# A change to a kernel

A Trainium2 kernel in raw Bass. Each change is traced through the code before it is run; then its result is given, and at the end why.

## The inputs

From the reference program:

~~~python
D_MODEL = 2048
BATCH = 1
SEQ = 512
DEPTH = 2
DEC_BATCH = 8
DEC_SEQ = 16
PAST_LEN = 128
CHUNK = 64
N_A_LAYERS = DEPTH // 2
N_B_LAYERS = DEPTH - N_A_LAYERS
MIX_WIDTH = (3 * D_MODEL) // 4
MEM_WIDTH = D_MODEL // 4
MEM_HEADS = 4
MEM_HEAD_DIM = MEM_WIDTH // MEM_HEADS
N_MEM = 256
SSM_GROUP = 16
SSM_GROUPS = MIX_WIDTH // SSM_GROUP
SSM_STATE = 64
SB_HEAD_DIM = 128
SB_HEADS = MIX_WIDTH // SB_HEAD_DIM
SB_BLOCK = 128
IN_WIDTH = 2 * MIX_WIDTH + 2 * MEM_WIDTH
OUT_WIDTH = MIX_WIDTH + MEM_WIDTH
EPS = 1e-6
DT_MIN = 1e-3
DT_MAX = 1e-1
kernel_name = 'yoco_s5_stickbreaking_stream_step'
~~~

The reference program's inputs, by name, type and shape:

~~~text
x_prompt: float32 [1, 512, 2048]
x_sample: float32 [8, 16, 2048]
cache_k: float32 [8, 128, 12, 128]
cache_v: float32 [8, 128, 12, 128]
cache_mem_k: float32 [2, 8, 256, 4, 128]
cache_mem_v: float32 [2, 8, 256, 4, 128]
state_ssm: float32 [1, 8, 96, 64, 2]
mem_prompt: float32 [1, 256, 2048]
w_in_a: float32 [1, 2048, 4096]
w_out_a: float32 [1, 2048, 2048]
g_pre_a: float32 [1, 2048]
g_post_a: float32 [1, 2048]
ssm_lam_re: float32 [1, 96, 64]
ssm_lam_im: float32 [1, 96, 64]
ssm_log_dt: float32 [1, 96]
ssm_b_re: float32 [1, 96, 64, 16]
ssm_b_im: float32 [1, 96, 64, 16]
ssm_c_re: float32 [1, 96, 16, 64]
ssm_c_im: float32 [1, 96, 16, 64]
ssm_d: float32 [1, 96, 16]
w_glu: float32 [1, 1536, 1536]
b_glu: float32 [1, 1536]
g_kv: float32 [2048]
w_kv: float32 [2048, 3072]
w_in_b: float32 [1, 2048, 4096]
w_out_b: float32 [1, 2048, 2048]
g_pre_b: float32 [1, 2048]
g_post_b: float32 [1, 2048]
w_mem_k: float32 [2, 2048, 512]
w_mem_v: float32 [2, 2048, 512]
~~~

## The kernel

This version passes the check below. Parts that the changes do not touch are left out, as marked.

~~~python
from contextlib import ExitStack
import math
import concourse.bass as bass
from concourse import mybir
F32 = mybir.dt.float32
F32R = mybir.dt.float32r
I32 = mybir.dt.int32
ALU = mybir.AluOpType
ACT = mybir.ActivationFunctionType
AX = mybir.AxisListType
ds = bass.ds
P = 128
D = 2048
KT = D // P
SEQ, NB, DSEQ, PAST = 512, 8, 16, 128
NT = SEQ // P + 1
TOK = NT * P
HALF = TOK // 2
MIX, MEMW = 1536, 512
MIXB = MIX // P
NBLK = (2 * MIX + 2 * MEMW) // P
MH, NM = 4, 256
# ... lines 23 to 27 left out
STEPS = 8
NC = TOK // STEPS
PC = SEQ // STEPS
JB = 8
# ... lines 32 to 55 left out
def build(nc, io, out, scr):
    with ExitStack() as ctx:
# ... lines 58 to 62 left out
        XH, XL = sb("XH", [P, KT, TOK], F32R), sb("XL", [P, KT, TOK], F32R)
        RAW = sb("RAW", [P, 2, 1024])
        WH, WL = sb("WH", [P, RING, 1024], F32R), sb("WL", [P, RING, 1024], F32R)
        EST = sb("EST", [P, 2, TOK])
# ... lines 67 to 70 left out
        FN = 20640
        FA = sb("FA", [P, FN])
        PS = ctx.enter_context(nc.psum_tensor("PS", [P, 8, 512], F32))
        def place(shapes, at=0):
            views = []
            for shape in shapes:
                n = int(math.prod(shape))
                v = FA[:, at:at + n]
                names = "abcde"[:len(shape)]
                if len(shape) > 1:
                    v = v.rearrange("p (" + " ".join(names) + ") -> p " + " ".join(names),
                                    **{names[k]: shape[k] for k in range(len(shape))})
                views.append(v)
                at += n
            assert at <= FN, at
            return views
# ... lines 87 to 91 left out
        at = 0
        for name, w, kts, cw, gcol, chunks, upc in (
# ... lines 94 to 100 left out
            phases[name] = Phase(name, w, upc, kts, cw, gcol, at)
            phases[name].chunks = chunks
            at += chunks * upc
        UNITS = at
# ... lines 105 to 164 left out
        s_xt, s_xh, s_xl = sem("rows_turned"), sem("turned_high"), sem("turned_low")
# ... lines 166 to 172 left out
        ROW, JUNK, ROW_ = place([(2, D), (D,), (2, D)])
        OUTROW, GB, JUNK2, ss4, RES_ = place([(NT, D), (D,), (RW,), (2, NT, 4), (D,)], at=2 * D)
        ROWS_IN = [ROW[:, 0], ROW[:, 1], ROW_[:, 0], ROW_[:, 1]]
        RES = [ROW[:, 0], ROW[:, 1], RES_]
        (U, CR, SR, CTH, W, FS, FO, KDS, BVT, TZ, HPZ, PW, PB, BR, BV, TMP, CP, BB, DT, KA, DTS) = place(
            [(2 * JB, NC), (2, P), (2 * P,), (384,), (2, JB, NC), (2, NB + 1, JB), (2 * P,), (JB, P), (2 * JB * P,),
             (2 * JB, P), (2, 2, JB, NC), (NPW, 2, PAIRS), (NPW, 2, JB), (2, JB, GH), (2, JB, STEPS, GH),
             (JB * (STEPS + 1) * GH,), (2, JB, STEPS + 1, GH), (2, JB, 2, GH), (G,), (6, 2, JB), (2 * JB,)])
        def x_rows(t):
            if t < NT - 1:
                return io["x_prompt"][0, P * t:P * t + P, :].rearrange("(c s) d -> s c d", s=STEPS)
            return io["x_sample"].rearrange("b (k s) d -> s (b k) d", s=STEPS)
# ... lines 185 to 209 left out
        def ssm_params(dve, mine):
# ... lines 211 to 213 left out
            dve.tensor_copy(PRD[0:G, :].rearrange("g (t h) -> g t h", h=GH),
                            DRW[0:G, :].unsqueeze(1).broadcast_to([G, STEPS, GH])).then_inc(s_parE, 1)
# ... lines 216 to 273 left out
        def complex_product(eng, mine, dst, a, b, t, ready=None):
            tt = eng.tensor_tensor
            mine(tt(dst[0], a[0], b[0], ALU.mult))
            mine(tt(t, a[1], b[1], ALU.mult))
            mine.wait()
            mine(tt(dst[0], dst[0], t, ALU.subtract))
            mine.wait()
            mine(tt(dst[1], a[0], b[1], ALU.mult))
            mine(tt(t, a[1], b[0], ALU.mult))
            mine.wait()
            if ready is not None:
                tt(dst[1], dst[1], t, ALU.add).then_inc(ready, 1)
                return
            mine(tt(dst[1], dst[1], t, ALU.add))
# ... lines 288 to 305 left out
        def ssm_pool(pool, mine, i):
# ... lines 307 to 322 left out
            full = [P, JB, STEPS, GH]
            b = tuple(BR[:, k, :, :].unsqueeze(2).broadcast_to(full) for k in range(2))
            qa = tuple(PB[:, 9:17, k, :].rearrange("p s j -> p j s").unsqueeze(3).broadcast_to(full) for k in range(2))
            t = TMP[:, 0:JB * STEPS * GH].rearrange("p (j s h) -> p j s h", j=JB, s=STEPS)
# ... lines 327 to 330 left out
            full = [P, JB, STEPS + 1, GH]
            c = tuple(CTH[:, k * P:(k + 1) * P].rearrange("p (j h) -> p j h", h=GH).unsqueeze(2).broadcast_to(full) for k in range(2))
            a = tuple(PB[:, 0:9, k, :].rearrange("p s j -> p j s").unsqueeze(3).broadcast_to(full) for k in range(2))
            t = TMP[:].rearrange("p (j s h) -> p j s h", j=JB, s=STEPS + 1)
# ... lines 335 to 415 left out
        def ssm_act(act, mine, i):
# ... lines 417 to 423 left out
            def second():
# ... lines 425 to 427 left out
                for q in range(2):
                    r = slice(q * ST, q * ST + ST)
                    ins = act.activation(BB[r, :, :, q, :], BV[r, :, :, STEPS - 1, :], ACT.Copy)
# ... lines 431 to 434 left out
                src = scr["in_a"][ds(i * 2, 2)].rearrange("m (g h) (s c) -> s h (m g) c", h=GH, s=STEPS)
                for s in range(STEPS):
# ... lines 437 to 440 left out
            def copy_v():
                for part in range(2):
# ... lines 443 to 445 left out
                    for j in range(4):
                        for q in range(2):
                            r = slice(q * ST, q * ST + ST)
# ... lines 449 to 451 left out
            def lags():
# ... lines 453 to 459 left out
                dst = scr["lags"].rearrange("(x j q) h m -> x (q h) j m", j=JB, q=2)[ds(i, 1)].rearrange("o a j m -> (o a) j m")
                act.dma_start(dst, KDS[0:32]).then_inc(s_kst, 16)
            def spread_lags():
# ... lines 463 to 465 left out
                src = scr["lags"].rearrange("(x g) h m -> x h g m", g=2 * JB)[ds(i, 1)].rearrange("o h g m -> (o h) g m")
                for s in range(STEPS):
                    act.dma_start(TZ[s * GH:s * GH + GH, :, s * GH:P], src[:, :, 0:P - s * GH]).then_inc(s_tz, 16)
            def late():
# ... lines 470 to 474 left out
                dst = out["ssm_sample"][0].rearrange("b (x j q) p r -> x b j (q p r)", q=2, j=JB)[ds(i, 1)].rearrange("o b j f -> (o b) j f")
                act.dma_start(dst, FO[0:64, :]).then_inc(s_fst, 16)
                dst = out["ssm_prompt"][0, 0].rearrange("(x j q) p r -> x j (q p r)", q=2, j=JB)[ds(i, 1)].rearrange("o j f -> (o j) f")
                act.dma_start(dst, FO[64:72, :]).then_inc(s_fst, 16)
                act.wait_ge(s_ye, i * 3 + 6)
                dst = scr["y"].rearrange("(x g) h (t c) -> x t h g c", g=2 * JB, t=STEPS)[ds(i, 1)].rearrange("o t h g c -> (o t) h g c")
                for t in range(STEPS):
                    act.dma_start(dst[t], YS[t * GH:t * GH + GH, :, :]).then_inc(s_yst, 16)
            return [early, second, None, copy_v, lags, spread_lags, None, None, late]
        def ssm_dve(dve, mine, i):
# ... lines 485 to 517 left out
            def fourth():
# ... lines 519 to 538 left out
                for q in range(2):
                    r = slice(q * ST, q * ST + ST)
# ... lines 541 to 546 left out
                dve.wait_ge(s_fT, i + 1)
                for k in range(2):
                    dve.tensor_copy(FS[:, k, 0:NB, :], sample[:, k, :, :, 1].rearrange("p j b -> p b j"))
                mine(dve.tensor_copy(FS[:, :, NB, :], W[:, :, :, PC - 1]))
                mine.wait()
                dve.wait_ge(s_u, i * 128 + 128)
                dve.tensor_tensor(YS, U[:], DTS[:].unsqueeze(2).broadcast_to([P, 2 * JB, NC]), ALU.mult).then_inc(s_fs, 1)
                dve.wait_ge(s_fs, i + 1)
            def late():
                for x, n in ((0, 6), (1, 6), (2, 4)):
                    dve.wait_ge(s_y, i * 3 + 4 + x)
                    o = YS[:, 6 * x:6 * x + n, :]
# ... lines 559 to 565 stand in the diff
        STEPS_M = [(4, "K", 0), (6, "S", 0), (8, "S", 1), (9, "P", 0), (10, "A", 0), (12, "S", 2), (13, "P", 1), (14, "A", 1),
                   (16, "S", 3), (17, "P", 2), (18, "A", 2), (19, "K", 1), (20, "K", 2), (21, "P", 3), (22, "s", 0),
                   (22, "A", 3), (23, "s", 1), (23, "K", 3), (24, "s", 2), (24, "K", 4), (25, "s", 3), (25, "K", 5),
                   (26, "s", 4), (26, "K", 6), (27, "s", 5), (27, "K", 7), (28, "s", 6), (28, "K", 8), (29, "s", 7),
                   (30, "T", 4), (33, "P", 4), (34, "V", 0), (34, "V", 1), (34, "V", 2), (35, "V", 3), (35, "V", 4),
                   (35, "V", 5), (35, "V", 6), (35, "V", 7)]
        TURNS = [(k, t) for _, k, t in STEPS_M if k in "KP" or (k, t) == ("s", NB - 1)]
        TURN = {x: n for n, x in enumerate(TURNS)}
        ROWS = [("K", 0, 0), ("V", -1, 1)] + [("K", b, (b + 1) % 3) for b in range(1, NB + 1)] + \
# ... lines 575 to 581 stand in the diff
        mm = {n: sem(f"mem_{n}") for n in PER_LAYER}
        def layer_wait(eng, l, name, count):
            eng.wait_ge(mm[name], l * PER_LAYER[name] + count)
        SRC = ("in_a", "in_b")
        DST = ("out_a", "out_b")
        def natural(v):
            return v.rearrange("p (c s) -> p s c", s=STEPS)
        def by_step(v):
            return v.rearrange("p (s c) -> p s c", s=STEPS)
        def stream_cols(v, b):
            return v[:, DSEQ * b:DSEQ * b + DSEQ]
        def mem_copied(eng, l, x):
            layer_wait(eng, l, "high_copied", TURN[x] + 1)
            layer_wait(eng, l, "low_copied", TURN[x] + 1)
        def mem_pe(pe, l, place_):
            for kind, t in [(k, t) for q, k, t in STEPS_M if q == place_]:
                if kind in "KP":
# ... lines 599 to 601 left out
                    if n and TURNS[n - 1][0] == "P":
                        layer_wait(pe, l, "gated", TURNS[n - 1][1] + 1)
                    if kind == "K":
                        layer_wait(pe, l, f"rows{SLOT['K', t]}", 16 * NTH["K", t])
                        src = KVS_[:, SLOT["K", t]]
                        tiles = [[src[:, mt, h * P:h * P + P] for h in range(MH)] for mt in range(2)]
                    else:
                        layer_wait(pe, l, "probs", t + 1)
                        tiles = [[MPR[:, h, mt * P:mt * P + P] for h in range(MH)] for mt in range(2)]
                    for mt in range(2):
                        for h in range(MH):
                            ins = pe.transpose(PS[:, 6 + mt, h * P:h * P + P], tiles[mt][h], ident[:])
                    ins.then_inc(mm["turned"], 1)
                elif kind == "S":
                    mem_copied(pe, l, ("K", 0))
                    if t == 0:
                        layer_wait(pe, l, "q_loaded", 16)
                        layer_wait(pe, 0, "q_ordered", 1)
                    else:
                        layer_wait(pe, l, "exps", t)
                    for h in range(MH):
                        ins = pe.matmul(PS[:, 4 + h // 2, (h % 2) * NM:(h % 2 + 1) * NM], MQ[:, h, P * t:P * t + P],
                                        KTM(0)[:, h, :], start=(h % 2 == 0), stop=True, skip_group_check=True)
                    ins.then_inc(mm["scores"], 1)
                elif kind == "s":
                    mem_copied(pe, l, ("K", t + 1))
                    if t == 0:
                        layer_wait(pe, l, "exps", 4)
                    for mt in range(2):
                        for h in range(MH):
                            ins = pe.matmul(stream_cols(PS[:, 4 + mt, h * P:h * P + P], t), KTM(t + 1)[:, h, mt * P:mt * P + P],
                                            stream_cols(MQ[:, h, SEQ:TOK], t), start=(t == 0 and h == 0), stop=True,
                                            skip_group_check=True)
                    if t == NB - 1:
                        ins.then_inc(mm["turned"], 1)
                elif kind == "T":
                    mem_copied(pe, l, ("s", NB - 1))
                    for mt in range(2):
                        for h in range(MH):
                            ins = pe.transpose(PS[:, 4 + h // 2, (h % 2) * NM + mt * P:(h % 2) * NM + mt * P + P], MPT[:, mt, h, :], ident[:])
                    ins.then_inc(mm["scores"], 1)
                elif kind == "A":
                    mem_copied(pe, l, ("P", t))
                    layer_wait(pe, l, "rows1", 16)
                    for h in range(MH):
                        for mt in range(2):
                            ins = pe.matmul(PS[:, 6, h * P:h * P + P], KVS_[:, 1, mt, h * P:h * P + P], MPT[:, mt, h, :],
                                            start=(h == 0 and mt == 0), stop=(mt == 1), skip_group_check=True)
                    ins.then_inc(mm["values"], 1)
                else:
                    mem_copied(pe, l, ("P", NT - 1))
                    layer_wait(pe, l, f"rows{SLOT['V', t]}", 16 * NTH["V", t])
                    for h in range(MH):
                        for mt in range(2):
                            ins = pe.matmul(stream_cols(PS[:, 6, h * P:h * P + P], t), KVS_[:, SLOT["V", t], mt, h * P:h * P + P],
# ... lines 657 to 682 stand in the diff
            def exps(t):
                layer_wait(act, l, "negmax", t + 1)
# ... lines 685 to 691 stand in the diff
                ins.then_inc(mm["exps"], 1)
            for kind, t in [(k, t) for q, k, t in STEPS_M if q // 4 == unit]:
# ... lines 694 to 703 stand in the diff
                elif kind == "s" and t == NB - 1:
                    layer_wait(act, l, "values", NT - 1)
                    act.activation(MPT[:, 0, :, :], tile_of_banks(4), ACT.Copy).then_inc(mm["high_copied"], 1)
                elif kind == "T" or (kind, t) == ("S", 0):
                    exps(t)
        def mem_dve(dve, mine, l, unit):
            def maxima(t):
                layer_wait(dve, l, "scores", t + 1)
                mine(dve.tensor_reduce(sm[:, t % 2, 0, :], PS[:, 4:6, :].rearrange("p b (h m) -> p (b h) m", h=2), AX.X, ALU.max))
                mine.wait()
                dve.tensor_scalar(sm[:, t % 2, 1, :], sm[:, t % 2, 0, :], -SCALE, None, ALU.mult).then_inc(mm["negmax"], 1)
            def probs(t):
                layer_wait(dve, l, "exps", t + 1)
                mine(dve.reciprocal(sm[:, t % 2, 3, :], sm[:, t % 2, 2, :]))
# ... lines 718 to 733 stand in the diff
                elif kind == "s" and t == NB - 1:
                    layer_wait(dve, l, "values", NT - 1)
                    dve.tensor_copy(MPT[:, 1, :, :], tile_of_banks(5)).then_inc(mm["low_copied"], 1)
                elif kind == "T" or (kind, t) == ("S", 0):
                    maxima(t)
                    probs(t)
                elif kind == "A":
                    layer_wait(dve, l, "values", t + 1)
                    gated(t)
                    if t < NT - 2:
                        probs(t + 1)
                elif (kind, t) == ("V", NB - 1):
                    layer_wait(dve, l, "value_stream", NB)
                    gated(NT - 1)
# ... lines 748 to 760 stand in the diff
                if slot >= 3:
                    last = [("s", NB - 1, 0)]
                for k, x, _ in last:
                    if (k, x) in TURN:
                        layer_wait(pool, l, "turned", TURN[k, x] + 1)
                    elif x < 0:
                        layer_wait(pool, l, "values", NT - 1)
                    else:
                        layer_wait(pool, l, "value_stream", x + 1)
                if kind == "K":
                    src = out["mem_k_prompt"][l, 0] if b == 0 else io["cache_mem_k"][l, b - 1]
                else:
                    src = out["mem_v_prompt"][l, 0] if b < 0 else io["cache_mem_v"][l, b]
                pool.dma_start(KVS_[:, slot], src.rearrange("(t p) h d -> p t (h d)", p=P)).then_inc(mm[f"rows{slot}"], 16)
        s_fh, s_fl, s_gel = sem("fill_high"), sem("fill_low"), sem("gelu_done")
        s_gt, s_gs, s_gm = [sem(f"gate_loaded{k}") for k in range(2)], sem("gate_sigmoid"), sem("gate_multiplied")
        s_gd, s_gd1, s_gd2, s_gsq, s_gq = (sem(f"b_gate_{n}") for n in ("once", "sigmoid", "twice", "quarter", "quarter_used"))
        s_am, s_gb_ld = [sem(f"branch_loaded{k}") for k in range(3)], sem("gate_block_loaded")
        SG, GT, GS = place([(2, TOK), (2, TOK), (2, TOK)])
        GB1, = place([(TOK,)], at=FN - KT * TOK - TOK)
        F_Y, F_A, F_B = 0, MIXB, MIXB + KT
        ORDER_A = list(range(MIXB, KT)) + list(range(MIXB))
        ORDER_B = [0, 1, 2, 3, 4, 5, 8, 9, 10, 11, 6, 7, 12, 13, 14, 15]
        def branch(k):
            return AM[:, k, :] if k < MIXB else MQ[:, k - MIXB, :]
        def fill_views(first, k):
            xh, xl, e = XH[:, k, :], XL[:, k, :], branch(k)
            if first == F_A and k < MIXB:
                xh, xl, e = natural(xh), natural(xl), by_step(e)
# ... lines 790 to 800 left out
        KVS, = place([(NT, RW)])
        s_kvst = [sem(f"kv_stored{t}") for t in range(NT)]
        KR, VR, KTB, QR, QT, TP, SP_, WT, SUM1, SUM0, OS = place(
            [(13, P), (13, P), (13, P), (TOK,), (TOK,), (3, 512), (3, 512), (3, 512), (2 * P,), (3 * P,), (TOK,)])
# ... lines 805 to 810 left out
        def sb_pe(pe, i, r):
# ... lines 812 to 819 left out
            def scores():
# ... lines 821 to 824 left out
                pe.matmul(PS[:, 5, 3 * P:], KTB[:, 4, :], QT[:, SEQ:TOK], start=False, stop=False, skip_group_check=True)
# ... lines 826 to 843 left out
            def values():
# ... lines 845 to 853 left out
                for b in range(NB):
                    c = slice(DSEQ * b, DSEQ * (b + 1))
# ... lines 856 to 863 left out
        def sb_pool(pool, mine, i):
            for r in range(2):
                h = i * 2 + r
                loop_wait(pool, s_kt, h * 4 + 4)
                for name, dst, s in (("k", KR, s_kr), ("v", VR, s_vr)):
                    if name == "v":
                        loop_wait(pool, s_o, h * 2 + 2)
                    hd = (slice(None), slice(None), ds(h, 1))
                    a = out[f"{name}_prompt"][0].rearrange("(t p) h d -> h p t d", p=P)[ds(h, 1)].rearrange("o p t d -> (o p) t d")
                    pool.dma_start(dst[:, 0:4, :], a).then_inc(s, 16)
                    a = out[f"{name}_sample"].rearrange("b i h d -> h (b i) d")[ds(h, 1)].rearrange("o p d -> (o p) d")
                    pool.dma_start(dst[:, 4, :], a).then_inc(s, 16)
                    a = io[f"cache_{name}"].rearrange("b p h d -> h p b d")[ds(h, 1)].rearrange("o p b d -> (o p) b d")
                    pool.dma_start(dst[:, 5:13, :], a).then_inc(s, 16)
# ... lines 878 to 887 left out
        def sb_act(act, i, r):
            h = i * 2 + r
            def turn():
# ... lines 891 to 893 left out
                act.dma_start(QR[:], scr["in_b"][ds(h, 1)].rearrange("o p n -> (o p) n")).then_inc(s_q, 16)
# ... lines 895 to 913 left out
            def output():
# ... lines 915 to 918 left out
                act.activation(OS[:, SEQ:TOK], PS[:, 4, 0:P], ACT.Copy).then_inc(s_oe, 1)
                act.wait_ge(s_oe, h * 2 + 4)
                act.dma_start(scr["out_b"][ds(h, 1)].rearrange("o p n -> (o p) n"), OS[:]).then_inc(s_ost, 16)
# ... lines 922 to 970 left out
        def unit_stationary(pe, ph, U, k, n, between=None):
# ... lines 972 to 974 left out
            for q in range(4):
# ... lines 976 to 980 left out
                for kt in range(ph.kts):
                    last = k == ph.upc - 1 and kt == ph.kts - 1
                    x = (slice(None), k * ph.kts + kt, slice(h * HALF, h * HALF + HALF))
                    w = (slice(None), kt, slice(m * P, m * P + P))
# ... lines 985 to 1000 left out
                    xh, xl = XH[:, k * ph.kts + kt, P * t:P * t + P], XL[:, k * ph.kts + kt, P * t:P * t + P]
                    first, last = k == 0 and kt == 0, k == ph.upc - 1 and kt == ph.kts - 1
                    pe.matmul(PS[:, t, :], xh, wh[:, kt, :], start=first, stop=False)
                    pe.matmul(PS[:, t, :], xh, wl[:, kt, :], start=False, stop=False)
                    ins = pe.matmul(PS[:, t, :], xl, wh[:, kt, :], start=False, stop=last)
                if t == tiles - 1:
                    ins.then_inc(s_wu, 1)
                elif k == ph.upc - 1:
                    ins.then_inc(s_bank[ph.name], 1)
        def bank_full(eng, ph, n, q, banks):
            if q == banks - 1:
                eng.wait_ge(s_wu, ph.upc * n + ph.first + ph.upc)
# ... lines 1013 to 1024 stand in the diff
                ins.then_inc(s_xt, 1)
        def turned_view(v, r, kg):
            v = v[:, 4 * kg:4 * kg + 4, :]
            if r < 2:
                return v[:, :, P * r:P * r + P]
            if r < 7:
                return v.rearrange("p k (s c) -> p k s c", s=STEPS)[:, :, :, 16 * (r - 2):16 * (r - 2) + 16]
            return v[:, :, P * (r - 7):P * (r - 7) + P]
        def bank_view(r, x):
            v = PS[:, turn_bank(x), :].rearrange("p (k m) -> p k m", k=4)
            return v if r < 2 or r >= 7 else v.rearrange("p k (s c) -> p k s c", s=STEPS)
        def turned_high(act, r):
            for kg in range(4):
                x = 4 * r + kg
                act.wait_ge(s_xt, x + 1)
                act.activation(turned_view(XH, r, kg), bank_view(r, x), ACT.Copy).then_inc(s_xh, 1)
        def turned_low(dve, r):
            for kg in range(4):
                x = 4 * r + kg
                dve.wait_ge(s_xh, x + 1)
                dve.tensor_tensor(turned_view(XL, r, kg), bank_view(r, x), turned_view(XH, r, kg).bitcast(F32),
                                  ALU.subtract).then_inc(s_xl, 1)
# ... lines 1047 to 1052 left out
            act.activation(junk, src, ACT.Square, accum_out=ss[:, col:col + 1]).then_inc(s_sq, 1)
        s_yout = sem("y_rows_stored")
        def inverse_rms(pool, order, k, summed, count):
            pool.wait_ge(summed, count)
            a = slice(k, k + 1)
            order(pool.tensor_scalar(rstd[:, a], ss[:, a], 1.0 / D, EPS, ALU.mult, ALU.add))
            order.wait()
            pool.tensor_tensor(rstd[:, a], rstd[:, a], nhalf[:, 0:1], ALU.pow).then_inc(s_rs, 1)
        @block.tensor
        def _(pe):
            pe.wait_ge(s_memset, 1)
            pe.wait_ge(s_memd, 32)
# ... lines 1065 to 1070 stand in the diff
            pe.wait_ge(s_vec, 1)
            for j, (src, n) in enumerate(((PRM[0:48, 0, :], 48), (PRM[0:48, 1, :], 48), (PRM[0:48, 2, :], 48), (PRD[0:G, :], G))):
                ins = pe.transpose(PS[:, 7, 64 + 48 * j:64 + 48 * j + n], src, ident[0:n, 0:n])
            ins.then_inc(s_parT, 1)
            ph = phases["mem"]
            pe.wait_ge(s_xl, 8)
            for n in range(4):
                for k in range(ph.upc):
                    unit_moving(pe, ph, ph.first + 8 * n + k, k, n, 2)
            pe.wait_ge(s_pw, 1)
            for t in range(NT):
                pe.wait_ge(s_row, t + 1)
                turn_rows(pe, t + 2, ROWS_IN[(t + 2) % 4])
            ph = phases["in_a"]
            pe.wait_ge(s_xl, 28)
# ... lines 1086 to 1092 left out
            def chunks_with_memory(ph, l):
                for n in range(13, 16):
                    for k in range(ph.upc):
                        at = ((n - 13) * 3 + k) * 4
                        unit_stationary(pe, ph, ph.upc * n + ph.first + k, k, n, (lambda q: mem_pe(pe, l, at + q)) if k < 3 else None)
# ... lines 1098 to 1102 left out
            pe.wait_ge(s_fl, F_Y + MIXB)
# ... lines 1104 to 1118 left out
            pe.wait_ge(s_xl, 48)
# ... lines 1120 to 1124 left out
                first, second = sb_pe(pe, i, 0), sb_pe(pe, i, 1)
                plan = {0: [first[0]], 1: [first[1]], 3: [first[2]], 4: [first[3], second[0]], 5: [second[1]], 7: [second[2]]}
                for x in range(8):
                    for f in plan.get(x, ()):
                        f()
                    n = i * 2 + 1 + x // 4
                    unit_stationary(pe, ph, (i * 2 + 1 + x // 4) * 4 + ph.first + x % 4, x % 4, n)
                second[3]()
            pe.wait_ge(s_oe, 26)
            chunks_with_memory(ph, 1)
            pe.wait_ge(s_ev["in_b"], 64)
            row_chunks(phases["out_b"], (F_B, ORDER_B))
# ... lines 1137 to 1146 stand in the diff
            ph = phases["mem"]
            for n in range(4):
                for k in range(ph.upc):
                    ahead(split_high, act, ph, ph.first + ph.upc * n + k, k)
                for t in range(2):
                    if n:
                        act.wait_ge(s_st["mem"][t], 16 * n)
                    stage_out(act, ph, n, t, 2, EST[:, t, 0:RW], 0, None, RW)
                    act.wait_ge(s_ev["mem"], 2 * n + t + 1)
                    dst = out["mem_k_prompt" if n % 2 == 0 else "mem_v_prompt"][n // 2, 0].rearrange("m h d -> m (h d)")
                    act.dma_start(dst[P * t:P * t + P, :], EST[:, t, 0:RW]).then_inc(s_st["mem"][t], 16)
                if n < 2:
# ... lines 1159 to 1165 left out
            for t in range(NT):
                turned_high(act, t + 2)
# ... lines 1168 to 1171 left out
            def store_blocks(name, n, col, q):
# ... lines 1173 to 1179 left out
                if h == 1:
                    act.wait_ge(s_ev[name], n * 4 + q + 1)
                    dst = scr[name][ds(col * 2 + m, 1)].rearrange("o p n -> (o p) n") if not isinstance(col, int) \
                        else scr[name][col * 2 + m]
                    act.dma_start(dst, EST[:, m, :]).then_inc(s_st[name][m], 16)
# ... lines 1185 to 1190 left out
                for q in range(4):
                    store_blocks(name, n, col, q)
            for t in range(2):
                act.wait_ge(s_st["mem"][t], 64)
            chunk("in_a", 0, 0)
            with act.Fori(0, BATCHES) as i:
                aux = ssm_act(act, mine, i)
                chunk("in_a", i * 2 + 1, i + 1, aux[0:4])
                chunk("in_a", i * 2 + 2, i + 10, aux[4:8])
                aux[8]()
            ph = phases["in_a"]
            for n in range(13, 16):
# ... lines 1203 to 1212 stand in the diff
                            act.activation(AM[:, kb, :], AM[:, kb, :], ACT.Gelu_apprx_tanh).then_inc(s_gel, 1)
                    if n == 15 and k:
                        act.wait_ge(s_wu, U)
                        for kb in range(4 * k - 4, 4 * k):
                            act.wait_ge(s_gel, kb + 1)
                            fill_high(act, F_Y, kb)
                for q in range(4):
                    store_blocks("in_a", n, n - 6, q)
            ph = phases["glu"]
            for n in range(ph.chunks):
                for k in range(ph.upc):
                    ahead(split_high, act, ph, ph.upc * n + ph.first + k, k)
                    if n == 0 and k == 0:
                        layer_wait(act, 0, "gated", NT)
                        act.wait_ge(s_wu, ph.first)
                        for kb in range(MIXB, KT):
# ... lines 1229 to 1234 left out
                    if k < 2:
# ... lines 1236 to 1239 left out
                        act.activation(GS[:, k, :], GT[:, k, :], ACT.Sigmoid).then_inc(s_gs, 1)
                for q in range(4):
# ... lines 1242 to 1245 left out
                    act.activation(SG[:, m, h * HALF:h * HALF + HALF], PS[:, q, 0:HALF], ACT.Sigmoid,
                                   bias=vec[:, 48 + 2 * n + m:49 + 2 * n + m]).then_inc(s_ev["glu"], 1)
            for kb in range(9, MIXB):
# ... lines 1249 to 1266 left out
            for t in range(NT):
                turned_high(act, 7 + t)
# ... lines 1269 to 1271 left out
            def kv_chunk(n, name, col):
# ... lines 1273 to 1279 left out
                for t in range(NT):
                    act.wait_ge(s_ev["kv"], n * NT + t + 1)
                    dst = out[f"{name}_prompt"][0].rearrange("l h d -> l (h d)")[P * t:P * t + P] if t < NT - 1 else \
                        out[f"{name}_sample"].rearrange("b i h d -> (b i) (h d)")
                    act.dma_start(dst[:, ds(col, RW)], KVS[:, t, :]).then_inc(s_kvst[t], 16)
# ... lines 1285 to 1290 left out
            chunk("in_b", 0, 0)
            with act.Fori(0, BATCHES) as i:
                first, second = sb_act(act, i, 0), sb_act(act, i, 1)
                def between():
                    first[3]()
                    second[0]()
                chunk("in_b", i * 2 + 1, i + 1, [first[0], first[1], None, first[2]])
                chunk("in_b", i * 2 + 2, i + 10, [between, second[1], None, second[2]])
                second[3]()
            ph = phases["in_b"]
            GATE_BLOCKS = [0, 1, 8, 9, 10, 11]
            def load_gate(j):
# ... lines 1303 to 1318 stand in the diff
                            act.wait_ge(s_gd2, j + 1)
                            if j < 5:
                                load_gate(j + 1)
                    if n == 15 and k:
                        act.wait_ge(s_wu, U)
                        for x in ORDER_B[0:4] if k == 1 else ORDER_B[4:6] if k == 2 else ORDER_B[6:10]:
                            fill_high(act, F_B, x)
                for q in range(4):
                    m, h = q // 2, slice(q % 2 * HALF, q % 2 * HALF + HALF)
                    bank_full(act, ph, n, q, 4)
                    if n > 13:
                        act.wait_ge(s_gq, 4 * (n - 14) + q + 1)
                    act.activation(EST[:, m, h], PS[:, q, 0:HALF], ACT.Sigmoid).then_inc(s_gsq, 1)
            act.wait_ge(s_gq, 12)
            layer_wait(act, 1, "gated", NT)
            act.wait_ge(s_wu, phases["out_b"].first)
            for x in ORDER_B[10:]:
                fill_high(act, F_B, x)
            out_rows_squared(1)
# ... lines 1338 to 1347 stand in the diff
            def row_normalised(t):
                dve.wait_ge(s_rs, t + 1)
                row = ROWS_IN[(t + 2) % 4]
                dve.tensor_scalar(row, row, rstd[:, t:t + 1], None, ALU.mult).then_inc(s_row, 1)
            ph = phases["mem"]
            for n in range(4):
                for k in range(ph.upc):
                    ahead(split_low, dve, ph, ph.first + ph.upc * n + k, k)
                if n == 0:
                    ssm_params3(dve, mine)
                if n == 2:
                    for t in range(NT - 1):
                        row_normalised(t)
            for t in range(NT):
                turned_low(dve, t + 2)
# ... lines 1363 to 1370 left out
            chunk(ph, 0)
            with dve.Fori(0, BATCHES) as i:
                mine.enter(i, DVE_SSM)
                aux = ssm_dve(dve, mine, i)
                chunk(ph, i * 2 + 1, aux[0:4])
                chunk(ph, i * 2 + 2, aux[4:8])
                aux[8]()
                mine.leave(BATCHES)
            for n in range(13, 16):
                for k in range(ph.upc):
                    ahead(split_low, dve, ph, ph.upc * n + ph.first + k, k)
                    if n == 13 and k == 0:
# ... lines 1383 to 1388 stand in the diff
            ph = phases["glu"]
            for n in range(ph.chunks):
                for k in range(ph.upc):
                    ahead(split_low, dve, ph, ph.upc * n + ph.first + k, k)
                    if n == 0 and k == 0:
                        for x in range(4):
                            fill_low(dve, F_A, x, ORDER_A[x])
                    if n == ph.chunks - 1 and k:
                        for kb in range(3 * k - 3, 3 * k):
                            fill_low(dve, F_A, 4 + kb, kb)
                for m in range(2):
                    kb = 2 * n + m
# ... lines 1401 to 1407 left out
            for kb in range(9, MIXB):
                fill_low(dve, F_A, 4 + kb, kb)
            def out_rows(l):
                ph = phases[DST[l]]
                for n in range(ph.chunks):
# ... lines 1413 to 1416 left out
                    for t in range(NT):
                        dve.wait_ge(s_osq[l], NT * n + t + 1)
                        c = slice(n * RW, n * RW + RW)
# ... lines 1420 to 1434 left out
            for t in range(NT):
                dve.wait_ge(s_rs, 10 + t + 1)
                dve.tensor_scalar(RES[t % 3], OUTROW[:, t, :], rstd[:, 10 + t:11 + t], None, ALU.mult).then_inc(s_row, 1)
                turned_low(dve, 7 + t)
# ... lines 1439 to 1443 left out
            chunk(ph, 5)
            ph = phases["in_b"]
            chunk(ph, 0)
            with dve.Fori(0, BATCHES) as i:
                mine.enter(i, 6)
                chunk(ph, i * 2 + 1, [None, sb_dve(dve, mine, i, 0)])
                chunk(ph, i * 2 + 2, [None, sb_dve(dve, mine, i, 1)])
                mine.leave(BATCHES)
            for n in range(13, 16):
                for k in range(ph.upc):
                    ahead(split_low, dve, ph, ph.upc * n + ph.first + k, k)
                    if n == 13 and k == 0:
# ... lines 1456 to 1462 stand in the diff
                        if 0 <= j < 6:
                            kb = (0, 1, 8, 9, 10, 11)[j]
                            dve.wait_ge(s_gb_ld, 16 * (j + 1))
                            dve.tensor_tensor(AM[:, kb, :], AM[:, kb, :], GB1[:], ALU.mult).then_inc(s_gd, 1)
                            dve.wait_ge(s_gd1, j + 1)
                            dve.wait_ge(s_gd, j + 1)
                            dve.tensor_tensor(AM[:, kb, :], AM[:, kb, :], GB1[:], ALU.mult).then_inc(s_gd2, 1)
                    if n == 15 and k:
                        for x in range(4) if k == 1 else range(4, 6) if k == 2 else range(6, 10):
                            fill_low(dve, F_B, x, ORDER_B[x])
                for q in range(4):
                    m, h, kb = q // 2, slice(q % 2 * HALF, q % 2 * HALF + HALF), 2 * (n - 12) + q // 2
# ... lines 1475 to 1478 left out
            for x in range(10, KT):
# ... lines 1480 to 1484 left out
        def _(pool):
# ... lines 1486 to 1530 left out
            def load_y():
                y = scr["y"].rearrange("(k g) h n -> k (g h) n", k=MIXB)
# ... lines 1533 to 1535 left out
            layer_wait(pool, 0, "gated", NT)
            for m in range(2):
                pool.wait_ge(s_st["in_a"][m], 256)
            for kb in range(MIXB):
                if kb >= 2:
                    pool.wait_ge(s_gm, kb - 1)
                pool.dma_start(GT[:, kb % 2, :], scr["in_a"][MIXB + kb]).then_inc(s_gt[kb % 2], 16)
# ... lines 1543 to 1548 left out
            for t in range(NT):
                pool.wait_ge(s_x1, t + 1)
                pool.dma_start(scr["x1"][P * t:P * t + P, :], OUTROW[:, t, :]).then_inc(s_x1st, 16)
# ... lines 1552 to 1565 left out
            def load_heads():
                for k in range(2):
                    pool.dma_start(AM[:, 6 * k:6 * k + 6, :], scr["out_b"][6 * k:6 * k + 6].rearrange("k p n -> p k n")).then_inc(s_am[k], 16)
            mem_pool(pool, 1, load_heads)
            pool.wait_ge(s_fl, F_B + KT)
            pool.dma_start(GB[:], io["g_post_b"].broadcast_to([P, D])).then_inc(s_gb, 16)
            for t in range(3):
                v = NT + t
                pool.dma_start(RES[v % 3], scr["x1"][P * t:P * t + P, :]).then_inc(s_resd[v % 3], 16)
            for t in range(NT):
                inverse_rms(pool, mine, 15 + t, s_osum, NT + t + 1)
            for t in range(NT):
                pool.wait_ge(s_x1, NT + t + 1)
                if t + 3 < NT:
                    v = NT + t
                    pool.dma_start(RES[v % 3], scr["x1"][P * (t + 3):P * (t + 4), :]).then_inc(s_resd[v % 3], 16)
                dst = out["y_prompt"][0, P * t:P * t + P, :] if t < NT - 1 else out["y_sample"].rearrange("b i d -> (b i) d")
                pool.dma_start(dst, OUTROW[:, t, :]).then_inc(s_yout, 16)
            pool.wait_ge(s_yout, 16 * NT)
_OUTS = [("y_prompt", (1, SEQ, D)), ("y_sample", (NB, DSEQ, D)), ("k_prompt", (1, SEQ, HEADS, P)), ("v_prompt", (1, SEQ, HEADS, P)),
         ("k_sample", (NB, DSEQ, HEADS, P)), ("v_sample", (NB, DSEQ, HEADS, P)), ("ssm_prompt", (1, 1, G, ST, 2)),
         ("ssm_sample", (1, NB, G, ST, 2)), ("mem_k_prompt", (2, 1, NM, MH, P)), ("mem_v_prompt", (2, 1, NM, MH, P))]
_SCRATCH = [("in_a", (NBLK, P, TOK)), ("in_b", (NBLK, P, TOK)), ("y", (G, GH, TOK)), ("lags", (G, GH, P)),
            ("out_a", (KT, P, TOK)), ("out_b", (KT, P, TOK)), ("x1", (TOK, D))]
def kernel(**inputs):
# ... lines 1591 to 1601 left out
    scr = {name: nc.dram_tensor(f"scratch_{name}", shape, F32, kind="Internal").ap() for name, shape in _SCRATCH}
    build(nc, io, out, scr)
    r = _run(nc, [arrays], core_ids=[0])
    return tuple(r.results[0][f"out_{name}"] for name, _ in _OUTS)
~~~

## The check

Each version is built for the chip and then run in the instruction-level simulator with its race detector on. The run must end, and the outputs must be finite and agree with the reference within bounds. A version can fail by a data race, a semaphore race, a deadlock, NaN or inf, wrong values, a read of memory that it has not written, or a refusal by the build. The simulator fills memory that was never written with NaN and refuses most reads of bytes that still belong to an earlier tile. The race detector takes semaphore waits and drains, with what follows from them, as order. Queue order serves between TensorE's matmuls and transposes, except in the row-tile case below; on another engine it does not order a compute instruction's write after an earlier compute instruction's read, whatever the distance. It also counts as data races, when nothing orders them, two engines on one PSUM bank and 32-partition quadrant, reads included; two matmuls from different row tiles of one tiling mode into one bank and quadrant; and two Pool instructions in which different Q7 cores both read or both write the same 16 partitions, the cores being counted from each operand's start partition. A wait on an engine's compute instruction covers its earlier compute instructions. Most reads of SBUF or PSUM bytes last written under another tensor's name are refused, padding included.

## Change 1, to the kernel above

~~~diff
--- before.py
+++ after.py
@@ -559,7 +559,8 @@
                     tt(o, o, PS[:, 4 + x, 0:n * NC].rearrange("p (g c) -> p g c", c=NC), ALU.add).then_inc(s_ye, 1)
             return [tables, None, None, first, second, third, fourth, None, late]
         MS, KVS_, MPR, MPT, sm = place([(MH, TOK), (5, 2, MEMW), (MH, NM), (2, MH, P), (2, 4, MH)])
-        GSTAGE = place([(2, NM * MH)], at=2 * TOK * 2 + 5 * 2 * MEMW)[0][:, :, 0:TOK]
+        QRAW, = place([(MH, TOK)], at=MH * TOK + 3 * 2 * MEMW)
+        GTMP = [FA[:, FN - KT * TOK - TOK:FN - KT * TOK], MPT[:].rearrange("p t h m -> p (t h m)")[:, 0:TOK]]
         MQ, AM = place([(MH, TOK), (MIXB, TOK)], at=FN - KT * TOK)
         def KTM(t):
             return KVS_[:, 3 + t % 2].rearrange("p t (h m) -> p (t h m)", h=MH).rearrange("p (h m) -> p h m", h=MH)
@@ -575,7 +576,7 @@
             [("V", b, (1, 2, 0, 4, 3, 1, 2, 0)[b]) for b in range(NB)]
         NTH = {(k, b): sum(1 for y in ROWS[:n] if y[2] == sl) + 1 for n, (k, b, sl) in enumerate(ROWS)}
         SLOT = {(k, b): sl for k, b, sl in ROWS}
-        PER_LAYER = {"q_loaded": 16, "q_ordered": 1, "g_loaded0": 32, "g_loaded1": 32, "gate_sigmoid": 4, "gate_ready": 4,
+        PER_LAYER = {"q_loaded": 16, "q_ordered": 1, "g_loaded": 16, "gate_sigmoid": 4, "gate_ready": 4,
                      "turned": len(TURNS), "high_copied": len(TURNS), "low_copied": len(TURNS), "scores": 5, "negmax": 5, "exps": 5, "probs": 5,
                      "values": 4, "value_stream": 8, "gated": 5}
         PER_LAYER |= {f"rows{k}": 16 * sum(1 for y in ROWS if y[2] == k) for k in range(5)}
@@ -657,26 +658,22 @@
                                             stream_cols(MPT[:, mt, h, :], t),
                                             start=(t == 0 and h == 0 and mt == 0), stop=(mt == 1), skip_group_check=True)
                     ins.then_inc(mm["value_stream"], 1)
-        def mem_start_act(act, l):
+        def mem_gates_act(act, l):
+            layer_wait(act, l, "g_loaded", 16)
             for h in range(MH):
-                layer_wait(act, l, f"g_loaded{h % 2}", 16 * (h // 2) + 16)
-                g, d = GSTAGE[:, h % 2, :], MS[:, h, :]
-                if l == 0:
-                    layer_wait(act, l, "q_ordered", 1)
-                    g, d = by_step(g), natural(d)
-                act.activation(d, g, ACT.Sigmoid).then_inc(mm["gate_sigmoid"], 1)
-        def mem_start_dve(dve, l):
-            layer_wait(dve, l, "q_loaded", 16)
-            if l == 0:
-                for h in range(MH):
-                    ins = dve.tensor_copy(natural(MQ[:, h, :]), by_step(MS[:, h, :]))
-                ins.then_inc(mm["q_ordered"], 1)
+                if h >= 2:
+                    layer_wait(act, l, "gate_ready", h - 1)
+                act.activation(GTMP[h % 2], MS[:, h, :], ACT.Sigmoid).then_inc(mm["gate_sigmoid"], 1)
+        def mem_gates_dve(dve, l):
             for h in range(MH):
                 layer_wait(dve, l, "gate_sigmoid", h + 1)
-                g, d = GSTAGE[:, h % 2, :], MS[:, h, :]
-                if l == 0:
-                    g, d = by_step(g), natural(d)
-                dve.tensor_tensor(d, g, d, ALU.mult).then_inc(mm["gate_ready"], 1)
+                dve.tensor_tensor(MS[:, h, :], MS[:, h, :], GTMP[h % 2], ALU.mult).then_inc(mm["gate_ready"], 1)
+        def mem_start_dve(dve, l):
+            if l == 0:
+                layer_wait(dve, l, "q_loaded", 16)
+                for h in range(MH):
+                    ins = dve.tensor_copy(natural(MQ[:, h, :]), by_step(QRAW[:, h, :]))
+                ins.then_inc(mm["q_ordered"], 1)
         def tile_of_banks(a):
             return PS[:, a, :].rearrange("p (h m) -> p h m", h=MH)
         def mem_act(act, l, unit):
@@ -685,7 +682,7 @@
                 if t:
                     layer_wait(act, l, "turned", TURN["P", t - 1] + 1)
                 else:
-                    layer_wait(act, l, "gate_ready", MH)
+                    layer_wait(act, 0, "q_ordered", 1)
                 for h in range(MH):
                     ins = act.activation(MPR[:, h, :], PS[:, 4 + h // 2, (h % 2) * NM:(h % 2 + 1) * NM], ACT.Exp,
                                          bias=sm[:, t % 2, 1, h:h + 1], scale=SCALE, accum_out=sm[:, t % 2, 2, h:h + 1])
@@ -694,10 +691,14 @@
                 if (kind, t) in TURN:
                     layer_wait(act, l, "turned", TURN[kind, t] + 1)
                 if kind == "K":
+                    if t == 0:
+                        layer_wait(act, 0, "q_ordered", 1)
                     act.activation(KTM(t)[:, :, 0:P], tile_of_banks(6), ACT.Copy).then_inc(mm["high_copied"], 1)
                 elif kind == "P":
                     if t:
                         layer_wait(act, l, "values", min(t, NT - 1))
+                    else:
+                        layer_wait(act, l, "gate_ready", MH)
                     act.activation(MPT[:, 0, :, :], tile_of_banks(6), ACT.Copy).then_inc(mm["high_copied"], 1)
                     if t < NT - 2:
                         exps(t + 1)
@@ -718,16 +719,30 @@
                 mine.wait()
                 dve.tensor_tensor(MPR[:], MPR[:], sm[:, t % 2, 3, :].unsqueeze(2).broadcast_to([P, MH, NM]), ALU.mult).then_inc(mm["probs"], 1)
             def gated(t):
-                c = slice(P * t, P * t + P)
-                dve.tensor_tensor(MQ[:, :, c], tile_of_banks(6), MS[:, :, c], ALU.mult).then_inc(mm["gated"], 1)
+                if t == 0:
+                    layer_wait(dve, l, "gate_ready", MH)
+                for h in range(0, MH, 2 if l == 0 else MH):
+                    dst, o = MQ[:, :, P * t:P * t + P], tile_of_banks(6)
+                    if l == 0:
+                        hh = slice(h, h + 2)
+                        dst, o = (v[:, hh].rearrange("p h (c s) -> p h c s", s=STEPS) for v in (dst, o))
+                        g = MS[:, hh].rearrange("p h (s c) -> p h c s", s=STEPS)[:, :, 16 * t:16 * t + 16, :]
+                    else:
+                        g = MS[:, :, P * t:P * t + P]
+                    ins = dve.tensor_tensor(dst, o, g, ALU.mult)
+                ins.then_inc(mm["gated"], 1)
             for kind, t in [(k, t) for q, k, t in STEPS_M if q // 4 == unit]:
                 if (kind, t) in TURN:
                     layer_wait(dve, l, "turned", TURN[kind, t] + 1)
                 if kind == "K":
+                    if t == 0:
+                        layer_wait(dve, 0, "q_ordered", 1)
                     dve.tensor_copy(KTM(t)[:, :, P:2 * P], tile_of_banks(7)).then_inc(mm["low_copied"], 1)
                 elif kind == "P":
                     if t:
                         layer_wait(dve, l, "values", min(t, NT - 1))
+                    else:
+                        layer_wait(dve, l, "gate_ready", MH)
                     dve.tensor_copy(MPT[:, 1, :, :], tile_of_banks(7)).then_inc(mm["low_copied"], 1)
                     if t < NT - 2:
                         maxima(t + 1)
@@ -748,13 +763,8 @@
         def mem_pool(pool, l, then):
             for n, (kind, b, slot) in enumerate(ROWS):
                 if n == 1:
-                    pool.dma_start(MS[:] if l == 0 else MQ[:], scr[SRC[l]][2 * MIXB:2 * MIXB + MH].rearrange("k p n -> p k n")).then_inc(mm["q_loaded"], 16)
-                    for h in range(2):
-                        pool.dma_start(GSTAGE[:, h, :], scr[SRC[l]][2 * MIXB + MH + h]).then_inc(mm[f"g_loaded{h}"], 16)
-                if n == 2:
-                    for h in range(2, MH):
-                        layer_wait(pool, l, "gate_ready", h - 1)
-                        pool.dma_start(GSTAGE[:, h % 2, :], scr[SRC[l]][2 * MIXB + MH + h]).then_inc(mm[f"g_loaded{h % 2}"], 16)
+                    pool.dma_start(QRAW if l == 0 else MQ[:], scr[SRC[l]][2 * MIXB:2 * MIXB + MH].rearrange("k p n -> p k n")).then_inc(mm["q_loaded"], 16)
+                    pool.dma_start(MS[:], scr[SRC[l]][2 * MIXB + MH:NBLK].rearrange("k p n -> p k n")).then_inc(mm["g_loaded"], 16)
                 if n == 4:
                     then()
                 last = [y for y in ROWS[:n] if y[2] == slot][-1:]
@@ -1013,12 +1023,12 @@
             else:
                 eng.wait_ge(s_bank[ph.name], (banks - 1) * n + q + 1)
         def turn_bank(x):
-            return 5 + x % 2 if x < 8 else 5 + (x - 8) % 3
+            return 5 + x % 3
         def turn_rows(pe, r, row):
             for kg in range(4):
                 x = 4 * r + kg
-                if x >= 2:
-                    pe.wait_ge(s_xl, x - 1 if x < 8 else max(8, x - 2))
+                if x >= 3:
+                    pe.wait_ge(s_xl, x - 2)
                 for j in range(4):
                     kt = 4 * kg + j
                     ins = pe.transpose(PS[:, turn_bank(x), j * P:(j + 1) * P], row[:, kt * P:(kt + 1) * P], ident[:])
@@ -1065,6 +1075,7 @@
             for r in range(2):
                 turn_rows(pe, r, ROWS_IN[r])
             pe.wait_ge(s_vecd, 64)
+            pe.wait_ge(s_xl, 8)
             pe.transpose(PS[:, 7, 0:60], VROW[0:60, :], ident[0:60, 0:60]).then_inc(s_vect, 1)
             pe.wait_ge(s_par, 64)
             pe.wait_ge(s_parE, 1)
@@ -1137,10 +1148,10 @@
         @block.scalar
         def _(act):
             mine = Order(act, s_act)
+            for r in range(2):
+                turned_high(act, r)
             for U in range(LEAD):
                 split_high(act, phases["mem"], U, U)
-            for r in range(2):
-                turned_high(act, r)
             act.wait_ge(s_vect, 1)
             act.activation(vec[:, 0:60], PS[:, 7, 0:60], ACT.Copy).then_inc(s_vec, 1)
             act.wait_ge(s_vec, 1)
@@ -1203,10 +1214,10 @@
                 for k in range(ph.upc):
                     U = ph.upc * n + ph.first + k
                     ahead(split_high, act, ph, U, k)
-                    if n == 13 and k == 0:
-                        mem_start_act(act, 0)
                     if k < 3:
                         mem_act(act, 0, (n - 13) * 3 + k)
+                    if n == 13 and k == 1:
+                        mem_gates_act(act, 0)
                     else:
                         act.wait_ge(s_am[n - 13], 16)
                         for kb in range(4 * (n - 13), 4 * (n - 13) + 4):
@@ -1303,16 +1314,17 @@
                 act.dma_start(GB1[:], scr["in_b"][MIXB + GATE_BLOCKS[j]]).then_inc(s_gb_ld, 16)
             for m in range(2):
                 act.wait_ge(s_st["in_b"][m], 208)
-            load_gate(0)
             for n in range(13, 16):
                 for k in range(ph.upc):
                     U = ph.upc * n + ph.first + k
                     ahead(split_high, act, ph, U, k)
-                    if n == 13 and k == 0:
-                        mem_start_act(act, 1)
                     if k < 3:
                         mem_act(act, 1, (n - 13) * 3 + k)
-                        j = (n - 13) * 3 + k - 1
+                    if n == 13 and k == 1:
+                        mem_gates_act(act, 1)
+                        layer_wait(act, 1, "gate_ready", MH)
+                        load_gate(0)
+                        j = (n - 13) * 3 + k - 2
                         if 0 <= j < 6:
                             act.wait_ge(s_gd, j + 1)
                             act.activation(GB1[:], GB1[:], ACT.Sigmoid).then_inc(s_gd1, 1)
@@ -1338,10 +1350,10 @@
         @block.vector
         def _(dve):
             mine = Order(dve, s_dve)
+            for r in range(2):
+                turned_low(dve, r)
             for U in range(LEAD):
                 split_low(dve, phases["mem"], U, U)
-            for r in range(2):
-                turned_low(dve, r)
             ssm_params(dve, mine)
             dve.wait_ge(s_vec, 1)
             ssm_params2(dve, mine)
@@ -1383,6 +1395,8 @@
                         mem_start_dve(dve, 0)
                     if k < 3:
                         mem_dve(dve, mine, 0, (n - 13) * 3 + k)
+                    if n == 13 and k == 1:
+                        mem_gates_dve(dve, 0)
                     if n == 15 and k:
                         for kb in range(4 * k - 4, 4 * k):
                             fill_low(dve, F_Y, kb, kb)
@@ -1456,7 +1470,9 @@
                         mem_start_dve(dve, 1)
                     if k < 3:
                         mem_dve(dve, mine, 1, (n - 13) * 3 + k)
-                        j = (n - 13) * 3 + k - 1
+                    if n == 13 and k == 1:
+                        mem_gates_dve(dve, 1)
+                        j = (n - 13) * 3 + k - 2
                         if j == 0:
                             for x in range(2):
                                 dve.wait_ge(s_am[x], 32)
~~~

### Trace

1. The diff, hunk by hunk.
 - GSTAGE goes. QRAW is placed at MH*TOK+3*2*MEMW, and GTMP is a column of FA plus the head of MPT.
 - PER_LAYER: `g_loaded0/1` become `g_loaded`, 16 per layer.
 - `mem_start_act` is replaced by `mem_gates_act` and `mem_gates_dve`. `mem_start_dve` only reorders q.
 - `mem_act` and `mem_dve` gain waits on `q_ordered` and `gate_ready`. `gated` reads MS in step order on layer 0.
 - `mem_pool`: two loads at n == 1, into QRAW or MQ and into MS.
 - `turn_bank` is 5 + x % 3 throughout. PE gains `pe.wait_ge(s_xl, 8)`. Scalar and Vector do their turns before the LEAD splits.
 - Scalar, layer 0: a new `if n == 13 and k == 1:` stands between `if k < 3:` and the old `else:`.
 - Scalar and Vector, layer 1: the same new `if` stands above the `j = ...` lines.

2. Space and aliasing. MS is 0..2560, KVS_ 2560..7680, MPR 7680..8704, MPT 8704..9728 (floats). QRAW starts at 2560+3072 = 5632 and ends at 8192, so it covers KVS_ slots 3 and 4 and half of MPR. Are they overwritten before q is reordered? KTM(0) is slot 3. Its two writers now wait `layer_wait(act, 0, "q_ordered", 1)` and the Vector counterpart, and `exps(0)` waits the same before MPR. `q_ordered` is incremented on the last of four Vector copies, and a wait on it covers the earlier ones. Closed.

3. GTMP[0] is 20640-10240-640 = 9760..10400, past MPT's end at 9728 and below MQ at 10400. GTMP[1] lies in MPT, whose first writers in both engines' "P", t = 0 branches wait `gate_ready` MH. For h = 2, Scalar waits gate_ready 1 before rewriting GTMP[0], and for h = 3, gate_ready 2. Vector's product waits gate_sigmoid h+1. The gate handshake holds.

4. `gated` on layer 0. MQ was made natural, so column c*8+s. `g` views MS as (s c), turned to c s, and takes c from 16t to 16t+16. For t = 4 that is 64..80, the last of 80. Two heads per instruction give [P,2,16,8] on all three operands, with one PSUM input. The increment on the last piece covers both. Values and shapes agree.

5. Turn banks. x = 3 reuses bank 5 and waits s_xl 1, which is the drain of x = 0. x = 8 uses bank 7 and waits s_xl 6, the drain of x = 5. The VROW transpose into bank 7 now follows s_xl 8, which covers x = 2 and x = 5. Scalar and Vector turn before splitting and the PE turns first, so no printed line puts a cycle at the start.

6. Scalar loop, chunks 13 to 15. The code after the change reads `if k < 3: mem_act(...)`, then `if n == 13 and k == 1: mem_gates_act(act, 0)`, then `else: act.wait_ge(s_am[n - 13], 16)` with the GELU loop. To which `if` does the `else` belong? Its column matches the new one. Before the change it ran only for k = 3 (the in_b schedule with x % 4 shows four units per chunk). Now it runs for every (n, k) except (13, 1).

7. First trip, n = 13, k = 0. Scalar waits s_am[0]. Does that hang? The increment comes from `then()` at pool row n = 4. Row 3 is ("K", 2, slot 0) and waits for turned K0. The PE turns K0 at place 4, which is unit 1, q = 0. Units 0 and 1 need splits issued ahead, and Scalar's `ahead` precedes the wait in program order. On the printed lines the PE reaches unit 1 and the pool reaches `then()`. The body of `load_y` is partly left out. No cycle is shown.

8. Then `act.activation(AM[:, kb, :], AM[:, kb, :], ACT.Gelu_apprx_tanh).then_inc(s_gel, 1)` runs for kb 0..3 at k = 0, again at k = 2, again at k = 3. Between k = 0 and k = 2, the `mem_act` waits on PE work that itself waited on Scalar's later copies, so those two passes have an order.

9. Between k = 2 and k = 3 there is no `mem_act` for k = 3. Only `ahead` stands between; its body is left out, but nothing printed waits on s_gel there. The k = 3 pass reads and writes AM[:, 0..3, :], which the k = 2 pass read and wrote. Queue order on Scalar does not order a write after an earlier read for the detector. For the Vector engine, the Trainium skill's page on VectorE's perf modes says same-engine succession does not make a read-after-write safe, and it reports the same for a ScalarE accumulator output used as the next op's scale. This pair is unordered on the printed lines.

10. Does a later wait close the GELU results for the fill? At n = 15, k = 3, the GELU writes kb 8..11 again, and the next lines are `act.wait_ge(s_wu, U)`, `act.wait_ge(s_gel, kb + 1)`, `fill_high(act, F_Y, kb)` for kb 8..11. s_gel was meant to stand at 12 after twelve GELUs. By now chunk 13 has given 3*4 = 12 and chunk 14 another 4*4 = 16, so the waits for 9..12 pass before the chunk-15 writes complete. The wait s_wu U concerns the PE's earlier units, which do not depend on these GELUs. Thus `fill_high` reads AM bytes just written by an unfinished Scalar instruction. This is a second unordered pair, independent of `ahead`.

11. Values. AM receives GELU of GELU of GELU for kb 0..3 and four applications for the others, so the result is wrong even where the order happens to hold.

12. Layer 1. `j = (n - 13) * 3 + k - 2` now sits inside `if n == 13 and k == 1:`, giving j = -1. `0 <= j < 6` never holds on either engine. Sigmoid of GB1, both products with AM, and Vector's waits `dve.wait_ge(s_am[x], 32)` all vanish. What removed waits protected? The later `fill_low` of F_B reads the heads loaded by pool DMA into AM; with the j == 0 waits gone, no printed Vector line waits on that load's own semaphore. Six gate blocks are also left unapplied. Whether other left-out lines wait on s_gd is not visible.

13. Weighing. The gate buffers, q reorder and turn banks hold up. The captured `else` in chunks 13 to 15 is met first: repeated in-place GELU on the same AM blocks without a completion wait, then fills whose s_gel thresholds are met by stale counts. Wrong values follow too, but the detector meets the unordered accesses first. A hang through left-out waits is a lesser possibility. The forecast is a data race.

Verdict before the run: it fails with a data race (chance of passing: 2 in 100).

### Result

The version failed with a data race.

~~~text
RaceCondition: Single-core race (core 0)
READ(FA) without proper synchronization with prior op WRITE(FA) which is Activation instruction #743, but this READ is only synchronized with Activation instructions through #738.
Prior Instruction I-7767 : ACT Activation wait:S[branch_loaded0]>=16 out=[dt.float32@FA_set+12960:[[20640, 128], [1, 640]]] in=[dt.float32@FA_set+12960:[[20640, 128], [1, 640]], 0, 1, 0] func=ActivationFunctionType.Gelu_apprx_tanh  update:S[gelu_done]++1
Current Instruction I-7778 : ACT Activation wait:S[branch_loaded0]>=16 out=[dt.float32@FA_set+12960:[[20640, 128], [1, 640]]] in=[dt.float32@FA_set+12960:[[20640, 128], [1, 640]], 0, 1, 0] func=ActivationFunctionType.Gelu_apprx_tanh  update:S[gelu_done]++1
~~~

## Trying a fix

Steps 6 and 9 found it: the captured `else` repeats the GELU, and likely the k = 2 and k = 3 passes meet on AM[:, 0, :] (FA+12960); #743 writes it, while the current READ is synchronized only through #738. Step 12 names the same slip in both layer 1 loops.

~~~diff
--- before.py
+++ after.py
@@ -1217,6 +1217,6 @@
                     if k < 3:
                         mem_act(act, 0, (n - 13) * 3 + k)
-                    if n == 13 and k == 1:
-                        mem_gates_act(act, 0)
+                        if n == 13 and k == 1:
+                            mem_gates_act(act, 0)
                     else:
                         act.wait_ge(s_am[n - 13], 16)
@@ -1321,8 +1321,8 @@
                     if k < 3:
                         mem_act(act, 1, (n - 13) * 3 + k)
-                    if n == 13 and k == 1:
-                        mem_gates_act(act, 1)
-                        layer_wait(act, 1, "gate_ready", MH)
-                        load_gate(0)
+                        if n == 13 and k == 1:
+                            mem_gates_act(act, 1)
+                            layer_wait(act, 1, "gate_ready", MH)
+                            load_gate(0)
                         j = (n - 13) * 3 + k - 2
                         if 0 <= j < 6:
@@ -1471,6 +1471,6 @@
                     if k < 3:
                         mem_dve(dve, mine, 1, (n - 13) * 3 + k)
-                    if n == 13 and k == 1:
-                        mem_gates_dve(dve, 1)
+                        if n == 13 and k == 1:
+                            mem_gates_dve(dve, 1)
                         j = (n - 13) * 3 + k - 2
                         if j == 0:
~~~

Nesting the gate blocks inside `if k < 3:` returns `else` to k = 3, so each AM block gets one GELU and s_gel ends at 12. On layer 1, j runs from 0 to 5 at units 2 to 7, ahead of the fills of blocks 8 to 11. GB1 shares GTMP[0], and load_gate(0) waits for all four gate products. The remaining risk is a second fault in left-out waits around QRAW or GTMP; it looks small. Chance of passing: 87 in 100.

The patched version passed the check.

The run confirms that the three hunks together pass the check; the patched version was not run on a chip. The patch cures the fault: each AM block gets one GELU again. No wait is added, and no part of the change is given up. No single hunk is proven, since none was tested alone. The pairing of k = 2 with k = 3 remains likely, as it rests on the left-out body of `ahead`.

## Why change 1 failed

Python binds an `else` to the `if` in its column. The race rule comes from the check's statement and the message: queue order on ScalarE does not order a read after an earlier write. Before the change no such order was needed, because each block's GELU ran once, at k = 3 behind `s_am`, and `fill_high` waited for `s_gel` at kb + 1.

A chip would give wrong values too: the code applies GELU three or four times, whatever the timing. For the race, the Trainium skill's VectorE page measures stale same-engine reads on DVE, and for ScalarE only an accumulator output used as the next scale.

The trace in hindsight. Step 6 decided it, by asking which `if` owns the `else`; steps 8 and 9 led to the likely pair. Step 9 rested on the left-out body of `ahead`, step 10 on that of `fill_high`, and step 7 on part of `load_y`. Step 6 took four units per chunk from the in_b schedule. The result settles step 7: the GELUs ran, so `s_am[0]` did not hang. It also settles step 9's doubt about `ahead`, if the pair is as said. The second pair of step 10 and the values of step 11 were not reached. The patched version lacks both: `s_gel` reaches 12 from twelve GELUs only. Step 12's dead gate code (j = -1) is also gone there, with `j` back under `if k < 3:`; that fault never showed in a run of its own.

To carry over. When a change inserts an `if` between an existing `if` and its `else`, or above lines of the same block, check by column which branch now owns each following line and list the trips on which it runs.
